# A change to a kernel

A Trainium2 kernel in raw Bass. Each change is traced through the code before it is run; then its result is given, and at the end why.

## The inputs

From the reference program:

~~~python
D_MODEL = 1024
BATCH = 1
SEQ = 512
DEPTH = 2
DEC_BATCH = 8
DEC_SEQ = 4
PAST_LEN = 2048
PAGE_SIZE = 128
SSM_GROUP = 16
N_GROUPS = D_MODEL // SSM_GROUP
SSM_STATE = 64
HEAD_DIM = 64
N_HEADS = D_MODEL // HEAD_DIM
N_KV_HEADS = 4
Q_PER_KV = N_HEADS // N_KV_HEADS
WINDOW = 128
NUM_BUCKETS = 32
MAX_DISTANCE = 128
D_FF = ((8 * D_MODEL // 3 + 127) // 128) * 128
CONV_WIDTH = 3
PLE_DIM = 256
N_A_LAYERS = DEPTH // 2
N_B_LAYERS = DEPTH - N_A_LAYERS
EPS = 1e-6
kernel_name = 'yoco_s5_swa_sink_convffn_step'
~~~

The reference program's inputs, by name, type and shape:

~~~text
x_prompt: float32 [1, 512, 1024]
x_sample: float32 [8, 4, 1024]
state_ssm_re: float32 [1, 8, 64, 64]
state_ssm_im: float32 [1, 8, 64, 64]
state_ffn_conv: float32 [2, 8, 2, 5632]
cache_k_win: float32 [8, 128, 4, 64]
cache_v_win: float32 [8, 128, 4, 64]
p_prompt: float32 [2, 1, 512, 256]
p_sample: float32 [2, 8, 4, 256]
g_mix: float32 [2, 1024]
g_ffn: float32 [2, 1024]
g_ple: float32 [2, 1024]
ssm_lam_re: float32 [1, 64, 64]
ssm_lam_im: float32 [1, 64, 64]
ssm_log_dt: float32 [1, 64]
ssm_b_re: float32 [1, 64, 64, 16]
ssm_b_im: float32 [1, 64, 64, 16]
ssm_c_re: float32 [1, 64, 16, 64]
ssm_c_im: float32 [1, 64, 16, 64]
ssm_d: float32 [1, 1024]
w_glu: float32 [1, 1024, 2048]
b_glu: float32 [1, 2048]
g_kv: float32 [1024]
w_k: float32 [1024, 256]
w_v: float32 [1024, 256]
k_norm: float32 [64]
w_q: float32 [1, 1024, 1024]
q_norm: float32 [1, 64]
sinks: float32 [1, 16]
w_o: float32 [1, 1024, 1024]
rel_bias: float32 [32, 16]
w_up: float32 [2, 1024, 5632]
conv_w: float32 [2, 3, 5632]
conv_b: float32 [2, 5632]
w_down: float32 [2, 2816, 1024]
w_ple_in: float32 [2, 256, 1024]
w_ple_gate: float32 [2, 1024, 1024]
~~~

## The kernel

This version passes the check below. Parts that the changes do not touch are left out, as marked.

~~~python
import math
from contextlib import ExitStack
import numpy as np
import concourse.bass as bass
from concourse import mybir
F32 = mybir.dt.float32
F32R = mybir.dt.float32r
I32 = mybir.dt.int32
ALU = mybir.AluOpType
ACT = mybir.ActivationFunctionType
AX_X = mybir.AxisListType.X
P = 128
D = 1024
KC = D // P
SEQ = 512
NSEQ = 8
STEPS = 4
NTOK = SEQ + NSEQ * STEPS
HT = NTOK // 2
HP = SEQ // 2
# ... lines 21 to 28 left out
FF = 2816
FC = FF // P
EXT = 2 + SEQ + NSEQ * (2 + STEPS)
CONV = EXT - 2
WKW = EXT + 4
TAIL0 = SEQ
KVH = 4
# ... lines 36 to 40 left out
PLE = 256
# ... lines 42 to 50 left out
V_GMIX, V_GFFN, V_GPLE, V_GKV, V_D, V_BGLU, V_KN, V_QN, V_N = 0, 16, 32, 48, 56, 64, 80, 81, 82
# ... lines 52 to 70 left out
    for row in range(P):
# ... lines 72 to 75 left out
class Chain:
    def __init__(self, eng, sem):
        self.eng, self.sem, self.base, self.k, self.i, self.per = eng, sem, 0, 0, None, 0
    def link(self, ins):
        self.k += 1
        ins.then_inc(self.sem, 1)
        at = self.base + self.k
        self.eng.wait_ge(self.sem, at if self.i is None else self.i * self.per + at)
    def enter(self, i, per):
        self.base += self.k
        self.k, self.i, self.per = 0, i, per
# ... lines 87 to 90 left out
def build(nc, x_prompt, x_sample, state_ssm_re, state_ssm_im, state_ffn_conv, cache_k_win, cache_v_win,
# ... lines 92 to 96 left out
    with ExitStack() as ctx:
        sems = {}
        def shared(name):
            stage, _, what = name.partition("_")
            if stage in ("n0", "n1", "n2", "n3", "n4", "n5", "n6", "xq") and what:
# ... lines 102 to 105 left out
                if what == "h":
                    return "residual_added", KC * (int(stage[1]) - 1)
                return "norm_" + what, KC * ("n1", "n2", "n3", "xq", "n4", "n5").index(stage)
            if stage in ("up0", "up1"):
# ... lines 110 to 116 stand in the diff
            name, _ = shared(name)
            if name not in sems:
                sems[name] = ctx.enter_context(nc.semaphore(name))
            return sems[name]
        def before(name):
            return shared(name)[1]
        base = (nc.sbuf_base + 31) // 32 * 32
        room = (nc.sbuf_usable_end - base) // 32 * 32
        ctx.enter_context(nc.sbuf_tensor("arena", [P, room // 4 - 8], F32))
# ... lines 126 to 133 left out
        perm = Region(base)
        H = perm("H", [P, KC, NTOK])
        n_at = perm.at
        NH = perm("NH", [P, KC, NTOK], F32R)
        nl_at = perm.at
        NL = perm("NL", [P, KC, NTOK], F32R)
        RAW = perm("RAW", [P, 2, SLOT, P])
        SPL = perm("SPL", [P, 2, 2, SLOT, P], F32R)
        WK = perm("WK", [P, 4, WKW])
        RSTD = perm("RSTD", [P, NTOK])
        ONES = perm("ONES", [P, P])
        BONES = perm("BONES", [P, P])
        IDN = perm("IDN", [P, P])
        VEC = perm("VEC", [P, V_N])
        CP = perm("CP", [P, 2, 4, FC * 2])
# ... lines 149 to 158 stand in the diff
        EROT = ph1("EROT", [P, 2, PAIRS, NBLK])
        CAC = ph1("CAC", [P, 5, 2, PAIRS, CG])
        H0 = ph1("H0", [P, 2, NSEQ, PAIRS])
# ... lines 162 to 167 left out
        PBD = ph1("PBD", [P, FQ, 2, 4, 32])
# ... lines 169 to 191 left out
        ff = Region(perm.at)
        AH = ff("AH", [P, FC, NTOK], F32R)
# ... lines 194 to 204 stand in the diff
        FSO = nc.alloc_sbuf_tensor_at("FSO", [PAIRS, 2, P], F32, offset=xs_at)
        VSO = nc.alloc_sbuf_tensor_at("VSO", [P, 2, 2, P], F32, offset=xs_at + 1024)
        PST = nc.alloc_sbuf_tensor_at("PST", [P, 5, PLE], F32, offset=fst.at + 32)
        at = Region(perm.at)
        QN = at("QN", [P, KC, NTOK])
        KN = at("KN", [P, 2, NTOK])
        VT = at("VT", [P, 2, NTOK])
# ... lines 212 to 225 left out
        VTS = at("VTS", [P, 2, 32])
        SM = at("SM", [P, 2, 6, 4])
        ux = Region(at.at)
        XQH = ux("XQH", [P, KC, NTOK], F32R)
        XQL = ux("XQL", [P, KC, NTOK], F32R)
# ... lines 231 to 234 left out
        ACC = ctx.enter_context(nc.psum_tensor("ACC", [P, 4, 512], F32))
        SS = ctx.enter_context(nc.psum_tensor("SS", [P, 2, 512], F32))
        MI = ctx.enter_context(nc.psum_tensor("MI", [P, 2, 512], F32))
        def acc(u):
            return ACC[:, 2 * u:2 * u + 2, 0:HT]
        def halves(row):
            return row.rearrange("p (h t) -> p h t", h=2)
        order = [("glu", 16), ("up0", 44), ("down0", 16), ("ple0", 8), ("kv", 4), ("q", 8), ("wo", 8),
                 ("up1", 44), ("down1", 16), ("ple1", 8)]
        first, at_ = {}, 0
        for name, n in order:
            first[name] = at_
            at_ += n
        def strip_of(name, n):
# ... lines 249 to 254 stand in the diff
            with nc.allow_non_contiguous_dma(reason="64 small elements"):
# ... lines 256 to 289 left out
            def stream(name, parts):
                def turn(i, free):
                    for u in range(2):
                        if free:
                            sp.wait_ge(sem("split_done"), i * 2 + (strip_of(name, u) - 1))
                        todo = parts(i, u)
                        for dst, src in todo:
                            sp.dma_start(dst, src).then_inc(LOAD[u], 64 // len(todo))
# ... lines 298 to 343 left out
        def _(pool):
# ... lines 345 to 387 left out
            def split(name, i, u, kt, count):
                n = i * 2 + strip_of(name, u)
                hi, lo = SPL[:, u, 0, 0:kt, :], SPL[:, u, 1, 0:kt, :]
                pool.wait_ge(LOAD[u], (n - u) * 32 + 64)
                if count:
                    pool.wait_ge(sem("strip_done"), n - 1)
# ... lines 394 to 406 left out
        def _(pe):
            mm = nc.tensor.matmul
            tr = nc.tensor.transpose
            def turn(out, in_, rows):
                return tr(out, in_, IDN[0:rows, 0:rows])
# ... lines 412 to 442 left out
            def sumsq(name, m, start=False, stop=False):
                pe.wait_ge(sem(name + "_sq"), m + 1 + before(name + "_sq"))
                for h in range(2):
                    last = mm(SS[:, h, 0:HT], ONES[:], SQ[:, HT * h:HT * h + HT], start=start, stop=stop)
                last.then_inc(sem(name + "_summed"), 1)
# ... lines 448 to 516 left out
            def product(u, out, kt, k0, xh, xl, start, stop, w0=0, ready=None):
                for k in range(kt):
                    if ready:
                        pe.wait_ge(sem(ready), k0 + k + 1 + before(ready))
                    for n, (w, x) in enumerate(((0, xh), (0, xl), (1, xh))):
                        for h in range(2):
                            last = mm(out[:, h, :], SPL[:, u, w, w0 + k, :], x[:, k0 + k, HT * h:HT * h + HT],
                                      start=start and k == 0 and n == 0, stop=stop and k == kt - 1 and n == 2)
# ... lines 525 to 532 stand in the diff
                    product(u, acc(u), KC, 0, NH, NL, True, True, ready=ready if u == 0 else None).then_inc(sem("strip_done"), 1)
            pe.wait_ge(sem("v_taken"), KC)
            glu(0, ready="z_split", free=False)
# ... lines 536 to 564 stand in the diff
                        if free:
                            pe.wait_ge(sem(name + ("_gate", "_val")[u]), i + before(name + ("_gate", "_val")[u]))
# ... lines 567 to 578 stand in the diff
                            pe.wait_ge(sem(norm + "_h"), i * 2 + (v - 1) + before(norm + "_h"))
# ... lines 580 to 602 stand in the diff
                    strip(name, i, u)
                    if not start:
# ... lines 605 to 614 stand in the diff
                    sumsq(norm, 0, start=True)
                with pe.Fori(1, KC // 2) as i:
                    one(i, 0)
                    if l == 0:
                        sumsq(norm, i * 2 - 1)
# ... lines 620 to 627 stand in the diff
            pe.wait_ge(sem("rb_dma"), 32)
# ... lines 629 to 636 left out
            for s in range(4):
                pe.wait_ge(sem("split_done"), strip_of("kv", s) + 1)
                if s >= 2:
# ... lines 640 to 645 stand in the diff
                pe.wait_ge(sem("split_done"), strip_of("q", s) + 1)
                pe.wait_ge(sem("kvq_taken"), s + 3)
                product(s % 2, acc(s % 2), KC, 0, XQH, XQL, True, True,
                        ready="xq_split" if s == 0 else None).then_inc(sem("strip_done"), 1)
# ... lines 650 to 653 left out
            pe.wait_ge(sem("head_done"), 2)
# ... lines 655 to 670 left out
            groups = [(kv, n) for kv in range(KVH) for n in range(4)]
# ... lines 672 to 706 left out
            pe.wait_ge(sem("head_done"), KC + 2)
            pe.wait_ge(sem("kvq_taken"), 12)
# ... lines 709 to 765 left out
            def wo(i, u, start=False):
                strip("wo", i, u)
                if not start:
                    pe.wait_ge(sem("n4_h"), i * 2 + (u - 1) + before("n4_h"))
                product(u, acc(u), KC, 0, NH, NL, True, True).then_inc(sem("strip_done"), 1)
            pe.wait_ge(sem("att_taken"), NG + 1)
            pe.wait_ge(sem("att_max"), 4 * (NG + 1))
# ... lines 773 to 784 stand in the diff
            pe.wait_ge(sem("n6_h"), KC + before("n6_h"))
# ... lines 786 to 797 left out
        def _(act):
            chain = Chain(act, sem("act_chain"))
            A = nc.scalar.activation
            def copy(out, in_, **kw):
                return A(out, in_, ACT.Copy, **kw)
            def store(dst, src):
                act.dma_start(dst, src).then_inc(sem("out"), 16)
                outs[0] += 16
            def square(name, m, src, first=False, count=None):
                act.wait_ge(sem(name + "_h"), m + 1 + before(name + "_h"))
                if not first:
                    act.wait_ge(sem(name + "_summed"), m + before(name + "_summed"))
                A(SQ, src, ACT.Square).then_inc(sem(name + "_sq"), 1)
# ... lines 811 to 821 stand in the diff
            for m in range(KC):
                act.wait_ge(sem("x_made"), m + 1)
                copy(halves(H[:, m, :])[:, :, 0:HP], MI[:, m % 2, :].rearrange("p (h t) -> p h t", h=2)).then_inc(sem("x_turned"), 1)
            act.wait_ge(sem("x_made"), KC + 1)
            copy(H[:].rearrange("p m (h t) -> p m h t", h=2)[:, :, :, HP:HT],
                 ACC[:, 0, 0:256].rearrange("p (m h t) -> p m h t", m=KC, h=2)).then_inc(sem("x_turned"), 1)
            act.wait_ge(sem("x_turned"), KC + 1)
            act.wait_ge(sem("vec_made"), 1)
            copy(VEC[:], SS[:, 1, 0:V_N]).then_inc(sem("vec_done"), 1)
# ... lines 831 to 842 left out
            def expand_b(f):
                src = PC[:, f, 0:512].rearrange("p (x c) -> p x c", c=CG)
                dst = PBD[:].rearrange("p q r j (a c) -> p (q r j) a c", a=2)
# ... lines 846 to 862 left out
            def gelu(f):
                act.wait_ge(sem("y_taken"), f + 1)
                if f:
                    act.wait_ge(sem("z_split"), f)
                A(ZT, YT, ACT.Gelu_apprx_tanh).then_inc(sem("gelu_done"), 1)
                act.wait_ge(sem("gelu_done"), f + 1)
                copy(NH[:, f, :], ZT).then_inc(sem("z_high"), 1)
            for f in range(KC):
# ... lines 871 to 898 left out
                last.then_inc(sem("h0_placed"), 1)
# ... lines 900 to 906 stand in the diff
            copy(VSO[:].rearrange("p r h n -> p (r h n)"), MI[:, 0, :]).then_inc(sem("fs_out"), 1)
            act.wait_ge(sem("fs_out"), 1)
            for r, (dp, ds_) in enumerate(((ssm_re_p, ssm_re_s), (ssm_im_p, ssm_im_s))):
# ... lines 910 to 912 left out
            def load_ffn(l):
                c = sem("cst_in%d" % l)
                act.dma_start(CST[:], state_ffn_conv[l].rearrange("b k n -> (b k) n")).then_inc(c, 16)
                act.dma_start(PST[:, 0:4, :], p_prompt[l, 0].rearrange("(b p) d -> p b d", p=P)).then_inc(c, 16)
                act.dma_start(PST[0:32, 4, :], p_sample[l].rearrange("b t d -> (b t) d")).then_inc(c, 16)
            act.wait_ge(sem("fs_ready"), 1)
            load_ffn(0)
            def gate(i):
                act.wait_ge(sem("strip_done"), i * 2 + 2)
                act.wait_ge(sem("glu_taken0"), i)
                A(halves(SG), acc(1), ACT.Sigmoid, bias=VEC[:, bass.ds(i + (V_BGLU + KC), 1)]).then_inc(sem("glu_taken1"), 1)
            act.wait_ge(sem("strip_done"), 2)
            act.wait_ge(sem("z_split"), KC)
# ... lines 926 to 987 stand in the diff
                sig(1, 1)
                if l == 0:
                    square(nxt, 0, H[:, 0, :], True)
                with act.Fori(1, KC // 2) as i:
                    for u in range(2):
                        one(i * 2 + u)
                        sig(i * 2 + u, u)
# ... lines 995 to 1000 stand in the diff
            act.dma_start(RB[0:NBUCK, :], rel_bias).then_inc(sem("rb_dma"), 16)
# ... lines 1002 to 1009 left out
# ... lines 1010 to 1016 stand in the diff
# ... lines 1017 to 1019 left out
# ... lines 1020 to 1026 stand in the diff
                    act.wait_ge(sem("head_summed"), n)
                A(SQ, src, ACT.Square).then_inc(sem("head_sq"), 1)
            def head_root(n):
                act.wait_ge(sem("head_summed"), n + 1)
                if n:
# ... lines 1032 to 1051 stand in the diff
                    if n >= 1:
# ... lines 1053 to 1114 left out
            last.then_inc(sem("att_high"), 1)
# ... lines 1116 to 1122 stand in the diff
            act.wait_ge(sem("out"), outs[0])
            for b in range(5):
# ... lines 1125 to 1128 left out
                copy(YS[0:rows, b % 2, :].rearrange("p (a n) -> p a n", a=2),
                     ACC[0:rows, 2 * (b % 2):2 * (b % 2) + 2, :]).then_inc(sem("y_done"), 1)
                act.wait_ge(sem("y_done"), b + 1)
                dst = y_prompt[0, P * b:P * b + P, :] if b < 4 else y_sample.rearrange("b t d -> (b t) d")
# ... lines 1133 to 1136 left out
        def _(dve):
# ... lines 1138 to 1140 left out
            TS = nc.vector.tensor_scalar
            cp = nc.vector.tensor_copy
            def STT(out, in0, scalar, in1, op0, op1):
                return nc.vector.scalar_tensor_tensor(out=out, in0=in0, scalar=scalar, in1=in1, op0=op0, op1=op1)
            M_, A_, S_ = ALU.mult, ALU.add, ALU.subtract
# ... lines 1146 to 1310 left out
            def skip(f):
                dve.wait_ge(sem("y_made"), f + 1)
                if f:
# ... lines 1314 to 1325 stand in the diff
                link(T(tv[0], H0[:, 0], a4[r], M_))
# ... lines 1327 to 1329 left out
                if r:
# ... lines 1331 to 1386 stand in the diff
                        link(STT(C, E[:, 1:1 + CONV], col(2), C, M_, A_))
                        STT(C, E[:, 0:CONV], col(1), C, M_, A_).then_inc(sem(name + ("_cg", "_cv")[u]), 1)
                    dve.wait_ge(sem(name + "_silu"), i + 1 + before(name + "_silu"))
                    dve.wait_ge(sem(name + "_cv"), i + 1 + before(name + "_cv"))
                    T(halves(TT[:])[:, :, 0:HP], WK[:, 2, 0:SEQ].rearrange("p (h t) -> p h t", h=2),
                      WK[:, 3, 0:SEQ].rearrange("p (h t) -> p h t", h=2), M_)
                    def smp(k):
                        return WK[:, k, 2 + SEQ:EXT].rearrange("p (h b s) -> p h b s", h=2, s=6)[:, :, :, 0:STEPS]
                    T(halves(TT[:])[:, :, HP:HT].rearrange("p h (b t) -> p h b t", t=STEPS), smp(2), smp(3), M_).then_inc(sem(name + "_prod"), 1)
                    dve.wait_ge(sem(name + "_high"), i + 1 + before(name + "_high"))
                    T(AL[:, i, :], TT[:], AH[:, i, :].bitcast(F32), S_).then_inc(sem(name + "_low"), 1)
                    dve.wait_ge(sem(name + "_low"), i + 1 + before(name + "_low"))
                with dve.Fori(0, FC) as i:
# ... lines 1400 to 1439 stand in the diff
            dve.wait_ge(sem("snk_in"), 32)
            link(cp(SBI[:, :, 0:P], SBT[:, :, 0:P]))
# ... lines 1442 to 1461 left out
            def scale(g, w0, w):
# ... lines 1463 to 1469 left out
            def rest(g):
                kv, n = g // 4, g % 4
                rows = slice(HD * (kv % 2), HD * (kv % 2) + HD)
                tok = HT * (n // 2) + P * (n % 2)
                dve.wait_ge(sem("att_high"), g + 1)
                T(NL[rows, 4 * (kv // 2):4 * (kv // 2) + 4, tok:tok + P], SS[rows, g % 2, :].rearrange("p (r t) -> p r t", r=4),
                  NH[rows, 4 * (kv // 2):4 * (kv // 2) + 4, tok:tok + P].bitcast(F32), S_).then_inc(sem("att_taken"), 1)
# ... lines 1477 to 1488 left out
            for kv in range(KVH):
                rows = slice(HD * (kv % 2), HD * (kv % 2) + HD)
                for h in range(2):
                    dst = (slice(4 * (kv // 2), 4 * (kv // 2) + 4), slice(HT * h + HP, HT * h + HT))
                    last = T(NL[rows, dst[0], dst[1]].rearrange("p r (b t) -> p r b t", t=STEPS),
                             SS[rows, 0, P * kv + 64 * h:P * kv + 64 * h + 64].rearrange("p (b r t) -> p r b t", b=4, r=4),
                             NH[rows, dst[0], dst[1]].bitcast(F32).rearrange("p r (b t) -> p r b t", t=STEPS), S_)
# ... lines 1496 to 1502 stand in the diff
               H[:].rearrange("p m (h t) -> p m h t", h=2)[:, :, :, HP:HT]).then_inc(sem("hsmp"), 1)
# ... lines 1504 to 1525 left out
~~~

## The check

Each version is built for the chip and then run in the instruction-level simulator with its race detector on. The run must end, and the outputs must be finite and agree with the reference within bounds. A version can fail by a data race, a semaphore race, a deadlock, NaN or inf, wrong values, a read of memory that it has not written, or a refusal by the build. The simulator fills memory that was never written with NaN and refuses most reads of bytes that still belong to an earlier tile. The race detector takes semaphore waits and drains, with what follows from them, as order. Queue order serves between TensorE's matmuls and transposes, except in the row-tile case below; on another engine it does not order a compute instruction's write after an earlier compute instruction's read, whatever the distance. It also counts as data races, when nothing orders them, two engines on one PSUM bank and 32-partition quadrant, reads included; two matmuls from different row tiles of one tiling mode into one bank and quadrant; and two Pool instructions in which different Q7 cores both read or both write the same 16 partitions, the cores being counted from each operand's start partition. A wait on an engine's compute instruction covers its earlier compute instructions. Most reads of SBUF or PSUM bytes last written under another tensor's name are refused, padding included.

## Change 1, to the kernel above

~~~diff
--- before.py
+++ after.py
@@ -110,7 +110,7 @@
                 return "up_" + what, FC * int(stage[2])
             if stage in ("ple0", "ple1"):
                 return "ple_" + what, KC * int(stage[3])
-            if name[:-1] in ("cst_in", "ct_done", "ct_made", "cs_turned", "cs_done", "p_made", "p_high", "p_done"):
+            if name[:-1] in ("cst_in", "ct_done", "ct_made", "cs_turned", "cs_done", "p_made", "p_high", "p_done", "cs_low"):
                 return name[:-1], {"cst_in": 48, "ct_done": FC // 2, "ct_made": FC // 2}.get(name[:-1], 1) * int(name[-1])
             return name, 0
         def sem(name):
@@ -149,10 +149,11 @@
         EPSB = perm("EPSB", [P, 1])
         TIC2 = perm("TIC2", [P, 1])
         TIC = perm("TIC", [P, 1])
-        TT = RSTD
         SQ = WK[:, 0, 0:NTOK]
-        NT = [WK[:, 1, 0:NTOK], WK[:, 2, 0:NTOK]]
+        NEW = WK[:, 1, 0:NTOK]
+        GATE = WK[:, 2, 0:NTOK]
         SG = WK[:, 3, 0:NTOK]
+        CTO = WK[0:18, 1:3, 0:512]
         U = nc.alloc_sbuf_tensor_at("U", [P, KC, NTOK], F32, offset=n_at)
         PC = nc.alloc_sbuf_tensor_at("PC", [P, KC, NTOK], F32, offset=nl_at)
         ph1 = Region(perm.at)
@@ -194,11 +195,11 @@
         AL = ff("AL", [P, FC, NTOK], F32R)
         PTH = ff("PTH", [P, 2, NTOK], F32R)
         PTL = ff("PTL", [P, 2, NTOK], F32R)
-        CSP = ff("CSP", [P, 2 * FC, 2 * NSEQ])
         CT = ff("CT", [P, 2 * FC, 18])
+        CSP = CT[:, :, 0:2 * NSEQ]
+        TT = ff("TT", [P, NTOK])
         fst = Region(perm.at)
         CST = fst("CST", [16, 2 * FF])
-        CTO = nc.alloc_sbuf_tensor_at("CTO", [18, 2 * FF], F32, offset=perm.at)
         yst = Region(perm.at)
         YS = yst("YS", [P, 2, D])
         HSMP = yst("HSMP", [P, KC, 32])
@@ -249,6 +250,7 @@
             return n + first[name]
         block = ctx.enter_context(nc.Block())
         outs = [0]
+        outs_mid = [0]
         @block.sync
         def _(sp):
             LOAD = [sem("load0"), sem("load1")]
@@ -525,8 +527,10 @@
                 return last
             def strip(name, i, u, per=2):
                 pe.wait_ge(sem("split_done"), i * per + (strip_of(name, u) + 1))
-            def glu(i, ready=None, free=True):
+            def glu(i, ready=None, free=True, between=(None, None)):
                 for u in range(2):
+                    if between[u]:
+                        between[u](0)
                     strip("glu", i, u)
                     if free:
                         pe.wait_ge(sem("glu_taken%d" % u), i + before("glu_taken%d" % u))
@@ -536,29 +540,30 @@
             glu(1)
             pe.wait_ge(sem("y_taken"), KC)
             sumsq("n1", 0, start=True)
-            with pe.Fori(2, KC) as i:
+            with pe.Fori(2, KC - 1) as i:
                 glu(i)
                 sumsq("n1", i - 1)
-            sumsq("n1", KC - 1, stop=True)
-            def up(l):
+            def turn_past(l):
                 name = "up%d" % l
                 pe.wait_ge(sem("cst_in%d" % l), 48 + before("cst_in%d" % l))
                 if l == 0:
                     pe.wait_ge(sem("fs_out"), 1)
-                    pe.wait_ge(sem("glu_taken1"), KC)
-                    pe.wait_ge(sem("glu_taken0"), KC)
-                else:
-                    pe.wait_ge(sem("n4_h"), KC + before("n4_h"))
                 for c in range(2 * FC):
-                    last = turn(MI[:, c // FC, 16 * (c % FC):16 * (c % FC) + 16], CST[:, P * c:P * c + P], 16)
+                    turn(MI[:, c // FC, 16 * (c % FC):16 * (c % FC) + 16], CST[:, P * c:P * c + P], 16)
+                for c in range(2):
+                    last = turn(MI[:, c, 16 * FC:16 * FC + 32], PST[0:32, 4, P * c:P * c + P], 32)
                 last.then_inc(sem("cs_turned%d" % l), 1)
+            def turn_ple(l):
                 pe.wait_ge(sem("cs_done%d" % l), 1 + before("cs_done%d" % l))
+                pe.wait_ge(sem("cs_low%d" % l), 1 + before("cs_low%d" % l))
                 for c in range(2):
                     for b in range(4):
-                        turn(MI[:, c, P * b:P * b + P], PST[:, b, P * c:P * c + P], P)
-                for c in range(2):
-                    last = turn(ACC[:, 3, 32 * c:32 * c + 32], PST[0:32, 4, P * c:P * c + P], 32)
+                        last = turn(MI[:, c, P * b:P * b + P], PST[:, b, P * c:P * c + P], P)
                 last.then_inc(sem("p_made%d" % l), 1)
+            glu(KC - 1, between=(turn_past, turn_ple))
+            sumsq("n1", KC - 2)
+            def up(l):
+                name, norm = "up%d" % l, "n%d" % (1 + 3 * l)
                 def body(i, ready=None, free=True):
                     for u in range(2):
                         strip(name, i, u)
@@ -567,12 +572,21 @@
                         elif u == 1:
                             pe.wait_ge(sem("p_done%d" % l), 1 + before("p_done%d" % l))
                         product(u, acc(u), KC, 0, NH, NL, True, True, ready=ready if u == 0 else None).then_inc(sem("strip_done"), 1)
-                body(0, "n%d_split" % (1 + 3 * l), False)
+                        if not free and u == 0:
+                            sumsq(norm, KC - 1, stop=True)
+                pe.wait_ge(sem(norm + "_h"), KC + before(norm + "_h"))
+                body(0, norm + "_split", False)
                 with pe.Fori(1, FC) as i:
                     body(i)
             def down(l):
                 name, norm, upn = "down%d" % l, "n%d" % (2 + 3 * l), "up%d" % l
-                def one(i, v, first=False, start=False):
+                def turn_last(g):
+                    if g >= 2:
+                        pe.wait_ge(sem("ct_done%d" % l), g - 1 + before("ct_done%d" % l))
+                    for c in range(4):
+                        last = turn(MI[0:18, g % 2, P * c:P * c + P], CT[:, 4 * g + c, :], P)
+                    last.then_inc(sem("ct_made%d" % l), 1)
+                def one(i, v, first=False, start=False, groups=((), ())):
                     for u in range(2):
                         pe.wait_ge(sem("split_done"), i * 4 + (strip_of(name, 2 * v + u) + 1))
                         if u == 0 and not start:
@@ -580,23 +594,22 @@
                         last = product(u, acc(v), SLOT, SLOT * u, AH, AL, u == 0, u == 1,
                                        ready=upn + "_low" if first else None)
                         last.then_inc(sem("strip_done"), 1)
+                        for g in groups[u]:
+                            turn_last(g)
                 pe.wait_ge(sem(upn + "_gate"), FC + before(upn + "_gate"))
-                one(0, 0, True, True)
+                one(0, 0, True, True, groups=((0, 1), (2, 3)))
                 pe.wait_ge(sem(upn + "_val"), FC + before(upn + "_val"))
-                one(0, 1, False, True)
+                one(0, 1, False, True, groups=((4, 5), (6, 7)))
                 sumsq(norm, 0, start=True)
-                with pe.Fori(1, KC // 2) as i:
+                one(1, 0, groups=((8, 9), (10,)))
+                sumsq(norm, 1)
+                one(1, 1)
+                sumsq(norm, 2)
+                with pe.Fori(2, KC // 2) as i:
                     one(i, 0)
                     sumsq(norm, i * 2 - 1)
                     one(i, 1)
                     sumsq(norm, i * 2)
-                sumsq(norm, KC - 1, stop=True)
-                for g in range(FC // 2):
-                    if g >= 2:
-                        pe.wait_ge(sem("ct_done%d" % l), g - 1 + before("ct_done%d" % l))
-                    for c in range(4):
-                        last = turn(MI[0:18, g % 2, P * c:P * c + P], CT[:, 4 * g + c, :], P)
-                    last.then_inc(sem("ct_made%d" % l), 1)
             def ple(l):
                 name, norm = "ple%d" % l, "n%d" % (3 + 3 * l)
                 def one(i, u, ready=None, start=False):
@@ -605,10 +618,12 @@
                         pe.wait_ge(sem(norm + "_h"), i * 2 + (u - 1) + before(norm + "_h"))
                     product(u, acc(u), KC, 0, NH, NL, True, True, ready=ready)
                     if ready:
+                        sumsq("n%d" % (2 + 3 * l), KC - 1, stop=True)
                         pe.wait_ge(sem("ct_done%d" % l), FC // 2 + before("ct_done%d" % l))
                     else:
                         pe.wait_ge(sem(name + "_in"), i * 2 + u + before(name + "_in"))
                     product(u, MI[:, :, 0:HT], 2, 0, PTH, PTL, True, True, w0=KC).then_inc(sem("strip_done"), 1)
+                pe.wait_ge(sem("n%d_h" % (2 + 3 * l)), KC + before("n%d_h" % (2 + 3 * l)))
                 one(0, 0, "n%d_split" % (2 + 3 * l), True)
                 one(0, 1, None, True)
                 if l == 0:
@@ -620,8 +635,6 @@
                     one(i, 1)
                     if l == 0:
                         sumsq(norm, i * 2)
-                if l == 0:
-                    sumsq(norm, KC - 1, stop=True)
             up(0)
             down(0)
             ple(0)
@@ -640,6 +653,8 @@
                     pe.wait_ge(sem("kvq_taken"), s - 1)
                 product(s % 2, acc(s % 2), KC, 0, NH, NL, True, True,
                         ready="n3_split" if s == 0 else None).then_inc(sem("strip_done"), 1)
+                if s == 0:
+                    sumsq("n3", KC - 1, stop=True)
                 if s in (1, 2):
                     head_sums(s - 1)
             for s in range(KC):
@@ -773,12 +788,17 @@
             wo(0, 0, True)
             wo(0, 1, True)
             sumsq("n4", 0, start=True)
-            with pe.Fori(1, KC // 2) as i:
+            with pe.Fori(1, KC // 2 - 1) as i:
                 wo(i, 0)
                 sumsq("n4", i * 2 - 1)
                 wo(i, 1)
                 sumsq("n4", i * 2)
-            sumsq("n4", KC - 1, stop=True)
+            turn_past(1)
+            wo(KC // 2 - 1, 0)
+            sumsq("n4", KC - 3)
+            turn_ple(1)
+            wo(KC // 2 - 1, 1)
+            sumsq("n4", KC - 2)
             up(1)
             down(1)
             ple(1)
@@ -811,11 +831,10 @@
             def root(name):
                 act.wait_ge(sem(name + "_summed"), KC + before(name + "_summed"))
                 A(halves(RSTD[:]), SS[:, :, 0:HT], ACT.Sqrt, bias=EPSB[:], scale=1.0 / D).then_inc(sem(name + "_root"), 1)
-            def high(name, dst):
-                with act.Fori(0, KC // 2) as i:
-                    for u in range(2):
-                        act.wait_ge(sem(name + "_nt"), i * 2 + (u + 1) + before(name + "_nt"))
-                        copy(dst[:, i * 2 + u, :], NT[u]).then_inc(sem(name + "_high"), 1)
+            def high(name, of, g0, dst):
+                with act.Fori(0, KC) as i:
+                    act.wait_ge(sem(of + "_h"), i + 1 + before(of + "_h"))
+                    A(dst[:, i, :], H[:, i, :], ACT.Copy, scale=VEC[:, bass.ds(i + g0, 1)]).then_inc(sem(name + "_high"), 1)
             for r in range(2):
                 act.wait_ge(sem("c_made"), r + 1)
                 copy(CAC[:, 0, r].rearrange("p q c -> p (q c)"), ACC[:, 2 + r, :]).then_inc(sem("c_turned"), 1)
@@ -900,7 +919,9 @@
                 if f:
                     act.wait_ge(sem("y_made"), f)
                     expand_c(f, 1, 4, CBD[:], "cbd_ready")
-                    gelu(f - 1)
+                if f >= 2:
+                    gelu(f - 2)
+            gelu(KC - 2)
             gelu(KC - 1)
             act.wait_ge(sem("fs_turned"), 1)
             copy(FSO[:].rearrange("q r n -> q (r n)"), MI[0:PAIRS, 1, 0:256])
@@ -926,62 +947,74 @@
             A(halves(SG), acc(1), ACT.Sigmoid, bias=VEC[:, V_BGLU + KC:V_BGLU + KC + 1]).then_inc(sem("glu_taken1"), 1)
             gate(1)
             square("n1", 0, H[:, 0, :], True)
-            with act.Fori(2, KC) as i:
+            with act.Fori(2, KC - 1) as i:
                 gate(i)
                 square("n1", i - 1, H[:, i - 1, :])
+            def take_small(l):
+                act.wait_ge(sem("cs_turned%d" % l), 1 + before("cs_turned%d" % l))
+                for a in range(2):
+                    copy(CSP[:, FC * a:FC * a + FC, :], MI[:, a, 0:16 * FC].rearrange("p (c n) -> p c n", n=16))
+                copy(PTH[:].rearrange("p c (h t) -> p c h t", h=2)[:, :, :, HP:HT],
+                     MI[:, :, 16 * FC:16 * FC + 32].rearrange("p c (h t) -> p c h t", h=2)).then_inc(sem("cs_done%d" % l), 1)
+                act.wait_ge(sem("p_made%d" % l), 1 + before("p_made%d" % l))
+                for c in range(2):
+                    last = copy(halves(PTH[:, c, :])[:, :, 0:HP], MI[:, c, :].rearrange("p (h t) -> p h t", h=2))
+                last.then_inc(sem("p_high%d" % l), 1)
+            take_small(0)
+            square("n1", KC - 2, H[:, KC - 2, :])
+            gate(KC - 1)
+            high("n1", "n1", V_GFFN, NH)
             square("n1", KC - 1, H[:, KC - 1, :])
             def up(l):
                 name, n0, norm = "up%d" % l, first["up%d" % l], "n%d" % (1 + 3 * l)
-                act.wait_ge(sem("cs_turned%d" % l), 1 + before("cs_turned%d" % l))
-                for a in range(2):
-                    last = copy(CSP[:, FC * a:FC * a + FC, :].rearrange("p c n -> p (c n)"), MI[:, a, 0:16 * FC])
-                last.then_inc(sem("cs_done%d" % l), 1)
-                act.wait_ge(sem("p_made%d" % l), 1 + before("p_made%d" % l))
-                for c in range(2):
-                    copy(halves(PTH[:, c, :])[:, :, 0:HP], MI[:, c, :].rearrange("p (h t) -> p h t", h=2))
-                copy(PTH[:].rearrange("p c (h t) -> p c h t", h=2)[:, :, :, HP:HT],
-                     ACC[:, 3, 0:64].rearrange("p (c h t) -> p c h t", c=2, h=2)).then_inc(sem("p_high%d" % l), 1)
                 root(norm)
-                high(norm, NH)
-                def body(i, start=False):
-                    for u, what in enumerate(("_gate", "_val")):
-                        act.wait_ge(sem("strip_done"), i * 2 + (n0 + u + 1))
-                        if not start:
-                            act.wait_ge(sem(name + ("_cg", "_cv")[u]), i + before(name + ("_cg", "_cv")[u]))
-                        E = WK[:, u, :]
-                        copy(E[:, 2:2 + SEQ].rearrange("p (h t) -> p h t", h=2), acc(u)[:, :, 0:HP])
-                        copy(E[:, 2 + SEQ:EXT].rearrange("p (h b s) -> p h b s", h=2, s=6)[:, :, :, 2:6],
-                             acc(u)[:, :, HP:HT].rearrange("p h (b t) -> p h b t", t=STEPS)).then_inc(sem(name + what), 1)
+                def body(i):
                     act.wait_ge(sem(name + "_cg"), i + 1 + before(name + "_cg"))
                     A(WK[:, 2, 0:CONV], WK[:, 2, 0:CONV], ACT.Silu).then_inc(sem(name + "_silu"), 1)
                     act.wait_ge(sem(name + "_prod"), i + 1 + before(name + "_prod"))
                     copy(AH[:, i, :], TT[:]).then_inc(sem(name + "_high"), 1)
-                body(0, True)
-                with act.Fori(1, FC) as i:
+                with act.Fori(0, FC) as i:
                     body(i)
-            def chunk_squares(name):
-                square(name, 0, H[:, 0, :], True)
-                with act.Fori(1, KC) as i:
-                    square(name, i, H[:, i, :])
             def down(l):
-                norm = "n%d" % (2 + 3 * l)
-                chunk_squares(norm)
-                for g in range(FC // 2):
+                norm, g0 = "n%d" % (2 + 3 * l), V_GPLE + KC * l
+                def take_last(g):
+                    b = g % 2
+                    used = g // 2 + (FC // 2 + 1 - b) // 2 * l
+                    if used:
+                        act.wait_ge(sem("ct_out%d" % b), 32 * used)
                     act.wait_ge(sem("ct_made%d" % l), g + 1 + before("ct_made%d" % l))
-                    copy(CTO[:, 512 * g:512 * g + 512], MI[0:18, g % 2, :]).then_inc(sem("ct_done%d" % l), 1)
-                act.wait_ge(sem("ct_done%d" % l), FC // 2 + before("ct_done%d" % l))
-                store(conv_p[l, 0], CTO[0:2, :])
-                store(conv_s[l].rearrange("b k n -> (b k) n"), CTO[2:18, :])
+                    copy(CTO[:, b, :], MI[0:18, b, :]).then_inc(sem("ct_done%d" % l), 1)
+                    act.wait_ge(sem("ct_done%d" % l), g + 1 + before("ct_done%d" % l))
+                    act.dma_start(conv_p[l, 0, :, 512 * g:512 * g + 512], CTO[0:2, b, :]).then_inc(sem("ct_out%d" % b), 16)
+                    act.dma_start(conv_s[l].rearrange("b k n -> (b k) n")[:, 512 * g:512 * g + 512],
+                                  CTO[2:18, b, :]).then_inc(sem("ct_out%d" % b), 16)
+                def high_square(m):
+                    act.wait_ge(sem(norm + "_h"), m + 1 + before(norm + "_h"))
+                    gain = VEC[:, g0 + m:g0 + m + 1] if isinstance(m, int) else VEC[:, bass.ds(m + g0, 1)]
+                    A(NH[:, m, :], H[:, m, :], ACT.Copy, scale=gain).then_inc(sem(norm + "_high"), 1)
+                    act.wait_ge(sem(norm + "_summed"), m + before(norm + "_summed"))
+                    A(SQ, H[:, m, :], ACT.Square).then_inc(sem(norm + "_sq"), 1)
+                for g in range(4):
+                    take_last(g)
+                high_square(0)
+                for g in range(4, 8):
+                    take_last(g)
+                high_square(1)
+                for g in range(8, FC // 2):
+                    take_last(g)
+                with act.Fori(2, KC) as i:
+                    high_square(i)
+                for b in range(2):
+                    act.wait_ge(sem("ct_out%d" % b), 32 * ((FC // 2 + 1 - b) // 2) * (l + 1))
             def ple(l):
                 name, norm, nxt, n0 = "ple%d" % l, "n%d" % (2 + 3 * l), "n%d" % (3 + 3 * l), first["ple%d" % l]
                 root(norm)
-                high(norm, NH)
                 def one(m, start=False):
-                    act.wait_ge(sem("strip_done"), m + (n0 + 1))
+                    act.wait_ge(sem(name + "_raw"), m + 1 + before(name + "_raw"))
                     if not start:
                         act.wait_ge(sem(name + "_in"), m + before(name + "_in"))
                 def sig(m, u):
-                    A(halves(SG), acc(u), ACT.Sigmoid).then_inc(sem(name + "_sig"), 1)
+                    A(SG, GATE, ACT.Sigmoid).then_inc(sem(name + "_sig"), 1)
                 one(0, True)
                 sig(0, 0)
                 one(1)
@@ -995,6 +1028,8 @@
                         if l == 0:
                             square(nxt, i * 2 + (u - 1), H[:, i * 2 + (u - 1), :])
                 if l == 0:
+                    act.wait_ge(sem("strip_done"), n0 + KC)
+                    high("n3", "n3", V_GKV, NH)
                     square(nxt, KC - 1, H[:, KC - 1, :])
             up(0)
             down(0)
@@ -1010,7 +1045,6 @@
             act.wait_ge(sem("rb_done"), 1)
             act.dma_start(bias_rows, RBR[:].unsqueeze(1).to_broadcast([16, P, BW])).then_inc(sem("rows_out"), 16)
             root("n3")
-            high("n3", NH)
             act.wait_ge(sem("rows_out"), 16)
             flat = bias_rows.rearrange("h a n -> h (a n)")
             def window(h0, h1, rows, cols):
@@ -1020,7 +1054,7 @@
             for b in range(NSEQ):
                 for k in range(KVH):
                     act.dma_start(SBT[16 * b:16 * b + 16, k, :], window(RQ * k, RQ * k + RQ, STEPS, WIN + STEPS)).then_inc(sem("sbt_in"), 16)
-            high("xq", XQH)
+            high("xq", "n3", V_GMIX + KC, XQH)
             def head_square(n):
                 src = KN[:, n, :] if n < 2 else QN[:, n - 2, :]
                 if n:
@@ -1032,20 +1066,8 @@
                     act.wait_ge(sem("head_done"), n)
                 A(halves(SG), SS[:, :, 0:HT], ACT.Sqrt, bias=EPSB[:], scale=1.0 / HD).then_inc(sem("head_root"), 1)
             for s in range(12):
-                act.wait_ge(sem("strip_done"), first["kv"] + s + 1)
                 if s == 0:
-                    act.wait_ge(sem("xq_split"), KC + before("xq_split"))
-                    act.wait_ge(sem("out"), outs[0])
-                a = acc(s % 2)
-                if s < 2:
-                    copy(KN[:, s, 0:SEQ].rearrange("p (h t) -> p h t", h=2), a[:, :, 0:HP])
-                    last = copy(KN[:, s, SEQ:NTOK].rearrange("p (h t) -> p h t", h=2), a[:, :, HP:HT])
-                elif s < 4:
-                    copy(halves(VT[:, s - 2, :]), a)
-                    last = copy(VTS[:, s - 2, :].rearrange("p (h t) -> p h t", h=2), a[:, :, HP:HT])
-                else:
-                    last = copy(halves(QN[:, s - 4, :]), a)
-                last.then_inc(sem("kvq_taken"), 1)
+                    outs_mid[0] = outs[0]
                 act.wait_ge(sem("kvq_taken"), s + 1)
                 n = s if s < 2 else s - 2
                 if s < 2 or s >= 4:
@@ -1116,7 +1138,15 @@
             act.wait_ge(sem("att_out"), NG + 1)
             act.wait_ge(sem("out"), outs[0])
             load_ffn(1)
-            chunk_squares("n4")
+            with act.Fori(0, KC - 2) as i:
+                act.wait_ge(sem("n4_h"), i + 1 + before("n4_h"))
+                A(SQ, H[:, i, :], ACT.Square).then_inc(sem("n4_sq"), 1)
+                act.wait_ge(sem("n4_summed"), i + 1 + before("n4_summed"))
+            take_small(1)
+            square("n4", KC - 2, H[:, KC - 2, :])
+            act.wait_ge(sem("strip_done"), first["up1"])
+            high("n4", "n4", V_GFFN + KC, NH)
+            square("n4", KC - 1, H[:, KC - 1, :])
             up(1)
             down(1)
             ple(1)
@@ -1314,12 +1344,15 @@
                     dve.wait_ge(sem("gelu_done"), f)
                 STT(YT.rearrange("p (c i) -> p i c", i=STEPS), U[:, f, :].rearrange("p (i c) -> p i c", i=STEPS),
                     VEC[:, V_D + f:V_D + f + 1], YV, M_, A_).then_inc(sem("y_taken"), 1)
+            def rest(f):
                 dve.wait_ge(sem("z_high"), f + 1)
                 T(NL[:, f, :], ZT, NH[:, f, :].bitcast(F32), S_).then_inc(sem("z_split"), 1)
             for f in range(KC):
                 scan(f)
                 if f:
                     skip(f - 1)
+                if f >= 2:
+                    rest(f - 2)
             a4 = [pr(j).unsqueeze(1).to_broadcast([P, NSEQ, PAIRS]) for j in (A4_RE, A4_IM)]
             tv = [V[:, j].rearrange("p q c -> p (q c)")[:, 0:NSEQ * PAIRS].rearrange("p (b q) -> p b q", b=NSEQ) for j in range(2)]
             for r in range(2):
@@ -1331,56 +1364,60 @@
                     last.then_inc(sem("fs_ready"), 1)
                 else:
                     link(last)
+            rest(KC - 2)
             skip(KC - 1)
-            with dve.Fori(0, KC) as i:
+            rest(KC - 1)
+            def glu(i):
                 dve.wait_ge(sem("strip_done"), i * 2 + 2)
                 dve.wait_ge(sem("glu_taken1"), i + 1)
-                STT(halves(NT[0]), acc(0), VEC[:, bass.ds(i + V_BGLU, 1)], halves(SG), A_, M_).then_inc(sem("glu_taken0"), 1)
+                bias = VEC[:, V_BGLU + i:V_BGLU + i + 1] if isinstance(i, int) else VEC[:, bass.ds(i + V_BGLU, 1)]
+                STT(halves(NEW), acc(0), bias, halves(SG), A_, M_).then_inc(sem("glu_taken0"), 1)
                 dve.wait_ge(sem("glu_taken0"), i + 1)
-                T(H[:, i, :], H[:, i, :], NT[0], A_).then_inc(sem("n1_h"), 1)
+                T(H[:, i, :], H[:, i, :], NEW, A_).then_inc(sem("n1_h"), 1)
                 dve.wait_ge(sem("n1_h"), i + 1 + before("n1_h"))
-            def normalize(name, g0, lo, hi, done):
-                def chunk(m, u, later=True):
-                    if later:
-                        dve.wait_ge(sem(done), m - 1 + before(done))
-                    STT(NT[u], H[:, m, :], VEC[:, bass.ds(m + g0, 1)] if later else VEC[:, g0 + m:g0 + m + 1], RSTD[:],
-                        M_, M_).then_inc(sem(name + "_nt"), 1)
-                def rest(m, u):
-                    dve.wait_ge(sem(name + "_high"), m + 1 + before(name + "_high"))
-                    T(lo[:, m, :], NT[u], hi[:, m, :].bitcast(F32), S_).then_inc(sem(done), 1)
-                chunk(0, 0, False)
-                chunk(1, 1, False)
-                rest(0, 0)
-                with dve.Fori(1, KC // 2) as i:
-                    chunk(i * 2, 0)
-                    rest(i * 2 - 1, 1)
-                    chunk(i * 2 + 1, 1)
-                    rest(i * 2, 0)
-                rest(KC - 1, 1)
+            def take_small(l):
+                dve.wait_ge(sem("cs_done%d" % l), 1 + before("cs_done%d" % l))
+                for c in range(2):
+                    last = T(halves(PTL[:, c, :])[:, :, HP:HT], MI[:, c, 16 * FC:16 * FC + 32].rearrange("p (h t) -> p h t", h=2),
+                             halves(PTH[:, c, :])[:, :, HP:HT].bitcast(F32), S_)
+                last.then_inc(sem("cs_low%d" % l), 1)
+                dve.wait_ge(sem("p_high%d" % l), 1 + before("p_high%d" % l))
+                for c in range(2):
+                    last = T(halves(PTL[:, c, :])[:, :, 0:HP], MI[:, c, :].rearrange("p (h t) -> p h t", h=2),
+                             halves(PTH[:, c, :])[:, :, 0:HP].bitcast(F32), S_)
+                last.then_inc(sem("p_done%d" % l), 1)
+            with dve.Fori(0, KC - 1) as i:
+                glu(i)
+            take_small(0)
+            glu(KC - 1)
+            def low(name, m, g0, hi, lo):
+                dve.wait_ge(sem(name + "_high"), m + 1 + before(name + "_high"))
+                STT(lo[:, m, :], H[:, m, :], VEC[:, bass.ds(m + g0, 1)], hi[:, m, :].bitcast(F32), M_, S_).then_inc(sem(name + "_split"), 1)
+            def lows(name, g0, hi, lo):
+                with dve.Fori(0, KC) as i:
+                    low(name, i, g0, hi, lo)
             def up(l):
                 name = "up%d" % l
-                dve.wait_ge(sem("p_high%d" % l), 1 + before("p_high%d" % l))
-                for c in range(2):
-                    T(halves(PTL[:, c, :])[:, :, 0:HP], MI[:, c, :].rearrange("p (h t) -> p h t", h=2),
-                      halves(PTH[:, c, :])[:, :, 0:HP].bitcast(F32), S_)
-                    last = T(halves(PTL[:, c, :])[:, :, HP:HT], ACC[:, 3, 32 * c:32 * c + 32].rearrange("p (h t) -> p h t", h=2),
-                             halves(PTH[:, c, :])[:, :, HP:HT].bitcast(F32), S_)
-                last.then_inc(sem("p_done%d" % l), 1)
                 norm = "n%d" % (1 + 3 * l)
+                lows(norm, V_GFFN + KC * l, NH, NL)
                 reciprocal_root(norm)
-                normalize(norm, V_GFFN + KC * l, NL, NH, norm + "_split")
-                dve.wait_ge(sem(norm + "_split"), KC + before(norm + "_split"))
                 for u in range(2):
                     link(nc.vector.memset(WK[:, u, 0:2], 0.0))
+                n0 = first[name]
                 def body(i, start=False):
                     for u, what in enumerate(("_gate", "_val")):
                         E, C = WK[:, u, :], WK[:, 2 + u, 0:CONV]
                         ch = i + FC * u
+                        dve.wait_ge(sem("strip_done"), i * 2 + (n0 + u + 1))
+                        T(E[:, 2:2 + SEQ].rearrange("p (h t) -> p h t", h=2), acc(u)[:, :, 0:HP], halves(RSTD[:])[:, :, 0:HP], M_)
+                        T(E[:, 2 + SEQ:EXT].rearrange("p (h b s) -> p h b s", h=2, s=6)[:, :, :, 2:6],
+                          acc(u)[:, :, HP:HT].rearrange("p h (b t) -> p h b t", t=STEPS),
+                          halves(RSTD[:])[:, :, HP:HT].rearrange("p h (b t) -> p h b t", t=STEPS), M_).then_inc(sem(name + what), 1)
                         dve.wait_ge(sem(name + what), i + 1 + before(name + what))
-                        link(cp(E[:, 2 + SEQ:EXT].rearrange("p (b s) -> p b s", s=6)[:, :, 0:2],
-                                CSP[:, ch, :].rearrange("p (b s) -> p b s", s=2)))
-                        cp(CT[:, ch, :].rearrange("p (j s) -> p j s", s=2),
-                           E[:, TAIL0:TAIL0 + 54].rearrange("p (j s) -> p j s", s=6)[:, :, 0:2])
+                        link(TS(E[:, 2 + SEQ:EXT].rearrange("p (b s) -> p b s", s=6)[:, :, 0:2],
+                                CSP[:, ch, :].rearrange("p (b s) -> p b s", s=2), 1.0, None, M_))
+                        TS(CT[:, ch, :].rearrange("p (j s) -> p j s", s=2),
+                           E[:, TAIL0:TAIL0 + 54].rearrange("p (j s) -> p j s", s=6)[:, :, 0:2], 1.0, None, M_)
                         def col(vec):
                             return CP[:, l, vec, bass.ds(ch, 1)] if not start else CP[:, l, vec, ch:ch + 1]
                         link(TS(C, E[:, 2:2 + CONV], col(3), col(0), M_, A_))
@@ -1400,40 +1437,62 @@
                     chain.enter(i, 6)
                     body(i)
                     chain.leave(FC)
-            def add_chunks(stage, norm, per):
+            def add_chunks(stage, norm, per, g0=None):
                 with dve.Fori(0, KC // 2) as i:
                     for u in range(2):
                         dve.wait_ge(sem("strip_done"), i * (2 * per) + (first[stage] + per * (u + 1)))
                         T(halves(H[:, i * 2 + u, :]), acc(u), halves(H[:, i * 2 + u, :]), A_).then_inc(sem(norm + "_h"), 1)
+                        if g0 is not None:
+                            dve.wait_ge(sem(norm + "_h"), i * 2 + (u + 1) + before(norm + "_h"))
+                            low(norm, i * 2 + u, g0, NH, NL)
             def ple(l):
                 name, norm, nxt = "ple%d" % l, "n%d" % (2 + 3 * l), "n%d" % (3 + 3 * l)
+                n0 = first[name]
                 reciprocal_root(norm)
-                normalize(norm, V_GPLE + KC * l, NL, NH, norm + "_split")
-                dve.wait_ge(sem(norm + "_split"), KC + before(norm + "_split"))
-                with dve.Fori(0, KC) as i:
-                    dve.wait_ge(sem(name + "_sig"), i + 1 + before(name + "_sig"))
-                    T(halves(NT[0]), MI[:, :, 0:HT], halves(SG), M_).then_inc(sem(name + "_in"), 1)
-                    dve.wait_ge(sem(name + "_in"), i + 1 + before(name + "_in"))
-                    T(H[:, i, :], H[:, i, :], NT[0], A_).then_inc(sem(nxt + "_h"), 1)
-                    dve.wait_ge(sem(nxt + "_h"), i + 1 + before(nxt + "_h"))
+                def one(i, u):
+                    m = i * 2 + u
+                    dve.wait_ge(sem("strip_done"), m + (n0 + 1))
+                    T(halves(GATE), acc(u), halves(RSTD[:]), M_).then_inc(sem(name + "_raw"), 1)
+                    dve.wait_ge(sem(name + "_sig"), m + 1 + before(name + "_sig"))
+                    T(halves(NEW), MI[:, :, 0:HT], halves(SG), M_).then_inc(sem(name + "_in"), 1)
+                    dve.wait_ge(sem(name + "_in"), m + 1 + before(name + "_in"))
+                    T(H[:, m, :], H[:, m, :], NEW, A_).then_inc(sem(nxt + "_h"), 1)
+                    dve.wait_ge(sem(nxt + "_h"), m + 1 + before(nxt + "_h"))
+                with dve.Fori(0, KC // 2) as i:
+                    one(i, 0)
+                    one(i, 1)
             up(0)
-            add_chunks("down0", "n2", 2)
+            add_chunks("down0", "n2", 2, V_GPLE)
             dve.wait_ge(sem("strip_done"), first["ple0"])
             nc.vector.memset(RB[NBUCK:NBUCK + 1, :], NEG).then_inc(sem("rb_mask"), 1)
             ple(0)
+            lows("n3", V_GKV, NH, NL)
             reciprocal_root("n3")
-            normalize("n3", V_GKV, NL, NH, "n3_split")
-            dve.wait_ge(sem("n3_split"), KC + before("n3_split"))
-            normalize("xq", V_GMIX + KC, XQL, XQH, "xq_split")
+            lows("xq", V_GMIX + KC, XQH, XQL)
             link(TS(VEC[:, V_QN:V_QN + 1], VEC[:, V_QN:V_QN + 1], HD ** -0.5, None, M_))
-            for n in range(10):
+            def head(n):
                 dve.wait_ge(sem("head_root"), n + 1)
                 link(nc.vector.reciprocal(SG, SG))
                 row, g = (KN[:, n, :], V_KN) if n < 2 else (QN[:, n - 2, :], V_QN)
-                if n < 2:
-                    STT(row, row, VEC[:, g:g + 1], SG, M_, M_).then_inc(sem("head_done"), 1)
+                STT(row, row, VEC[:, g:g + 1], SG, M_, M_).then_inc(sem("head_done"), 1)
+            for s in range(12):
+                dve.wait_ge(sem("strip_done"), first["kv"] + s + 1)
+                if s == 0:
+                    dve.wait_ge(sem("out"), outs_mid[0])
+                a, rs = acc(s % 2), halves(RSTD[:])
+                if s < 2:
+                    T(KN[:, s, 0:SEQ].rearrange("p (h t) -> p h t", h=2), a[:, :, 0:HP], rs[:, :, 0:HP], M_)
+                    last = T(KN[:, s, SEQ:NTOK].rearrange("p (h t) -> p h t", h=2), a[:, :, HP:HT], rs[:, :, HP:HT], M_)
+                elif s < 4:
+                    T(halves(VT[:, s - 2, :]), a, rs, M_)
+                    last = T(VTS[:, s - 2, :].rearrange("p (h t) -> p h t", h=2), a[:, :, HP:HT], rs[:, :, HP:HT], M_)
                 else:
-                    STT(row, row, VEC[:, g:g + 1], SG, M_, M_).then_inc(sem("head_done"), 1)
+                    last = T(halves(QN[:, s - 4, :]), a, rs, M_)
+                last.then_inc(sem("kvq_taken"), 1)
+                n = s if s < 2 else s - 2
+                if (s < 2 or s >= 4) and n >= 1:
+                    head(n - 1)
+            head(9)
             NG = 16
             dve.wait_ge(sem("bias_in"), 16)
             dve.wait_ge(sem("sbt_in"), 16 * NSEQ * KVH)
@@ -1496,7 +1555,7 @@
             last.then_inc(sem("att_taken"), 1)
             add_chunks("wo", "n4", 1)
             up(1)
-            add_chunks("down1", "n5", 2)
+            add_chunks("down1", "n5", 2, V_GPLE + KC)
             ple(1)
             dve.wait_ge(sem("out"), outs[0])
             cp(HSMP[:].rearrange("p m (h t) -> p m h t", h=2),
~~~

### Trace

1. Hunks in order.
 - `cs_low` becomes a shared semaphore with step 1 per layer.
 - `TT` leaves `RSTD`. `NEW`, `GATE` and `CTO` become views of `WK` rows 1, 2 and 1 to 2.
 - `CSP` becomes a view of `CT`, and `TT` moves into the `ff` region.
 - `outs_mid` is added.
 - PE: `glu` gains `between`. `up`'s transposes become `turn_past` and `turn_ple` (MI). The last `sumsq` of a norm moves into the next stage (SS), and `turn_last` goes between the down strips (MI, `ct_made`/`ct_done`). The wo tail is unrolled around `turn_past(1)` and `turn_ple(1)`.
 - ACT: `high` reads H with a gain. `gelu` lags by two. `take_small`, the CTO stores on `ct_out0/1`, and a sigmoid on `GATE` are added.
 - DVE: `rest` is split from `skip`. `glu`, `take_small`, `low` and `lows` are added, RSTD is applied after the products, and the KV/Q evacuation moves here.

2. Space. The old CSP plus CT was 2816 + 3168 = 5984 bytes per partition. The new CT plus TT is 3168 + 2176 = 5344, so the `ff` region shrinks. `CSP` and `CT` share one tensor name. In `up`, `link(TS(E..., CSP[:, ch, :]...))` waits for the read of CSP before the TS that writes `CT[:, ch, :]`, so the alias holds.

3. Gelu lag: is there a cycle? DVE runs scan 2, skip 1, rest 0. `skip(1)` waits `gelu_done` 1, which is ACT's `gelu(0)` at f=2, and that needs `y_taken` 1 from `skip(0)`, already issued. At the tail, `gelu(6)` needs `y_taken` 7 (`skip(6)`) and `z_split` 6 (`rest(5)`), both inside the DVE loop. `rest(6)` follows, then `skip(7)` with `gelu_done` 7, then `gelu(7)` with `z_split` 7. The printed lines show no cycle; lines 871 to 898 are left out.

4. Layer 0 small turns. PE's loop ends with `glu(6)` and `sumsq("n1", 5)`. `glu(7)` then calls `turn_past(0)` at u=0. It writes MI columns 0 to 351 and 352 to 383 of each bank, after `fs_out` 1 and `cst_in` 48. The product waits `glu_taken0` 7, which DVE `glu(6)` gives before `take_small(0)`. At u=1, `turn_ple(0)` waits `cs_done` 1 and `cs_low` 1. ACT copies and raises `cs_done`; DVE's `take_small(0)` then raises `cs_low`. PE raises `p_made`, ACT `p_high`, DVE `p_done`. ACT touches MI again only after `p_made`, which follows `cs_low`, so the three engines never share a bank here.

5. Does `high("n1", ...)` overwrite NH while the glu still reads z? `gate(KC - 1)` waits `strip_done` 16 on the same queue first, so all sixteen products are complete. DVE's `low` waits `n1_high`, which covers NL too.

6. Norm root. ACT's last square waits `n1_summed` 7, which is `sumsq("n1", KC - 2)`. PE does `sumsq(norm, KC - 1, stop=True)` after its first up product, and that product needs only `n1_split` from `lows`, ahead of `reciprocal_root`. No cycle forms. `acc(0)` and `acc(1)` are free because PE waits `n1_h` 8.

7. DVE in `up`. Links per body: three per u, six in all, equal to `chain.enter(i, 6)`. E is rewritten after the previous body's wait on `_low`, so its earlier reads are complete. A TT rewrite is held by the same wait. RSTD stays live, and ACT's next root comes only after all `n2_h`, which follow DVE's up.

8. CTO. Even g are 0, 2, ..., 10: six groups, final wait 32*6 = 192. Odd g are five, final wait 160. `(12 - b)//2` gives 6 and 5. A third group, g=2, waits 32 on `ct_out0`. Each wait asks for every increment issued so far on its semaphore. The waits stand before `root(norm)`, and PLE's DVE write to `GATE` comes after the reciprocal stage. The inner lines of `reciprocal_root` are left out.

9. PLE and KV. `GATE` is rewritten after `_sig`, and `NEW` after the `_h` wait. `high("n3", ...)` waits `strip_done` for all eight PLE strips before it writes NH. In KV, DVE's `head(n - 1)` waits `head_root`; ACT's `head_square` waits `kvq_taken`, raised just before. PE supplies `head_sums` after one more strip. No cycle shows in the printed lines.

10. Layer 1 on PE. wo runs strips 0 and 1, then i=1 and 2, with `sumsq` through chunk 4. `turn_past(1)` waits `cst_in` 96, loaded by ACT after `att_out`, and raises `cs_turned` to 2. `wo(3, 0)` and `sumsq("n4", 5)` follow. ACT's loop gives `n4_sq` 6 after `n4_h` 6, which needs only strips through `wo(2, 1)`. PE arrives at `turn_ple(1)`.

11. The waits there are `cs_done1` at 1 + 1 = 2 and `cs_low1` at 1 + 1 = 2. ACT's `take_small(1)` is called after its six squares, so `cs_done` reaches 2. Who raises `cs_low` to 2? The only increment is `last.then_inc(sem("cs_low%d" % l), 1)` in DVE's `take_small`.

12. DVE's calls: `take_small(0)` stands between the glu loop and `glu(KC - 1)`. For layer 1 the DVE code reads `add_chunks("wo", "n4", 1)`, then `up(1)`. The new `up` begins with `lows`, `reciprocal_root` and the memsets, without the small split. `add_chunks` with `g0=None` only adds. Could an omitted line call it? The function is new in this diff and omitted lines are unchanged, so none can. `cs_low` therefore stays at 1.

13. Consequence. PE stops at `cs_low` >= 2. `p_made` never reaches 2, so ACT stops in `take_small(1)`. DVE's `add_chunks` gets chunk 6 from `wo(3, 0)`, then waits for the last wo strip, which PE never issues. Load and Pool queues drain and stop. Even past that point, PE's `p_done1` wait of 2 in `up(1)` would have no producer.

14. Ranking. The missing layer 1 split is certain on every schedule. Before it, the riskiest accesses are the early PTH/CT writes over the phase 1 region and the shared MI banks. The MI handoff is closed in step 4, and no earlier race was established. The ACT Copy with a `[P, 1]` scale remains a small build question, since the Trainium skill describes scale as possibly a per-partition pointer. The forecast is a deadlock in layer 1, with PE waiting on `cs_low`.

Verdict before the run: it deadlocks (chance of passing: 3 in 100).

### Result

The version deadlocked.

~~~text
DeadlockException: Deadlock detected!
simulate(): machine quiescent with 25 timeline(s) still parked — deadlock:
  core 0 I-10120: parked on SemWait { wait: SyncWait { sync_type: semaphore, id: 115, ant_name: Some("split_done"), wait_mode: sem_ge_reg, wait_value: None, wait_reg: Some("SP_tmp_531") }, receive_overhead_ns: 0 }
  core 0 I-10207: parked on SemWait { wait: SyncWait { sync_type: semaphore, id: 126, ant_name: Some("strip_done"), wait_mode: sem_ge_reg, wait_value: None, wait_reg: Some("DVE_tmp_9784") }, receive_overhead_ns: 11 }
  core 0 I-1117: parked on SemWait { wait: SyncWait { sync_type: semaphore, id: 126, ant_name: Some("strip_done"), wait_mode: sem_ge_reg, wait_value: None, wait_reg: Some("Pool_tmp_1099") }, receive_overhead_ns: 35 }
  core 0 I-5484: parked on SemWait { wait: SyncWait { sync_type: semaphore, id: 160, ant_name: Some("cs_low"), wait_mode: sem_ge_imm, wait_value: Some(2), wait_reg: None }, receive_overhead_ns: 29 }
[cut]
~~~

## Trying a fix

Steps 11 to 13 found it: I-5484 is PE in `turn_ple(1)`, wanting `cs_low` 2; the `strip_done` and `split_done` waits printed before the cut follow. The repair is DVE's `take_small(1)` between chunks 6 and 7, since chunk 7 needs the strip behind `turn_ple(1)`.

~~~diff
--- before.py
+++ after.py
@@ -1438,12 +1438,19 @@
                     body(i)
                     chain.leave(FC)
-            def add_chunks(stage, norm, per, g0=None):
-                with dve.Fori(0, KC // 2) as i:
+            def add_chunks(stage, norm, per, g0=None, small=None):
+                def chunk(i, u):
+                    dve.wait_ge(sem("strip_done"), i * (2 * per) + (first[stage] + per * (u + 1)))
+                    T(halves(H[:, i * 2 + u, :]), acc(u), halves(H[:, i * 2 + u, :]), A_).then_inc(sem(norm + "_h"), 1)
+                    if g0 is not None:
+                        dve.wait_ge(sem(norm + "_h"), i * 2 + (u + 1) + before(norm + "_h"))
+                        low(norm, i * 2 + u, g0, NH, NL)
+                looped = KC // 2 if small is None else KC // 2 - 1
+                with dve.Fori(0, looped) as i:
                     for u in range(2):
-                        dve.wait_ge(sem("strip_done"), i * (2 * per) + (first[stage] + per * (u + 1)))
-                        T(halves(H[:, i * 2 + u, :]), acc(u), halves(H[:, i * 2 + u, :]), A_).then_inc(sem(norm + "_h"), 1)
-                        if g0 is not None:
-                            dve.wait_ge(sem(norm + "_h"), i * 2 + (u + 1) + before(norm + "_h"))
-                            low(norm, i * 2 + u, g0, NH, NL)
+                        chunk(i, u)
+                if small is not None:
+                    chunk(looped, 0)
+                    take_small(small)
+                    chunk(looped, 1)
             def ple(l):
                 name, norm, nxt = "ple%d" % l, "n%d" % (2 + 3 * l), "n%d" % (3 + 3 * l)
@@ -1554,5 +1561,5 @@
                              NH[rows, dst[0], dst[1]].bitcast(F32).rearrange("p r (b t) -> p r b t", t=STEPS), S_)
             last.then_inc(sem("att_taken"), 1)
-            add_chunks("wo", "n4", 1)
+            add_chunks("wo", "n4", 1, small=1)
             up(1)
             add_chunks("down1", "n5", 2, V_GPLE + KC)
~~~

Chunks 0 to 6 need only strips before `turn_ple(1)`. ACT then raises `cs_done` to 2, DVE `cs_low` to 2, and `p_made`, `p_high` and `p_done` follow before chunk 7. `n4_h` still gains eight, and MI passes from engine to engine as in layer 0. The risk is a second fault in layer 1, which the deadlock hid: the `PTL` write over attention space, the `ct_out` counts in their second round, or the final values. Chance of passing: 80 in 100.

The patched version passed the check.

The pass confirms that `take_small(1)` between chunks 6 and 7 cures the fault: `cs_low` and `p_done` get their layer 1 increments, and the risks named in the forecast brought no failure. It gives up no part of the change. The code shows another place, between chunks 5 and 6, since of the wo chunks `cs_done` needs only the six that bring `n4_h` to 6. The attention lines that last use MI and most of the bytes under `PTH` are left out, so for those the pass is the evidence. The patched version was not run on a chip.

## Why change 1 failed

The deciding rule comes from the code: a threshold above all the increments that will come is never met. The Trainium skill ("Debugging Trainium Hangs") names unsatisfiable semaphore waits as a usual cause of hangs, so a chip would hang too (not run). Before the change, DVE's `up(l)` did the small split itself, and so did it for both layers.

The trace in hindsight. The forecast of the trace was right. Steps 11 and 12 decided it and hold: the wait is 1 + 1 = 2, the one producer adds 1 per call, and only `take_small(0)` is called.

These numbers hold on a recount: 2816 + 3168 = 5984 against 3168 + 2176 = 5344; three links per `u`, six per body; 32*6 = 192 and 32*5 = 160; `cst_in` 48 + 48 = 96.

Steps 3 and 8 rested partly on left-out lines and said so. The doubt in step 14 about an ACT Copy with a `[P, 1]` scale is settled for the build and the simulator, since the patched version keeps that form and passed. The second missing producer in step 13, for `p_done1`, is real, and the same added call supplies it.

To carry over. When a change moves a per-layer block out of a shared routine into a helper called at hand-picked places, list the calls on every engine for every layer and compare the total increments with the last layer's threshold.
